# A change to a kernel

A Trainium2 kernel in Tile. Each change is traced through the code before it is run; then its result is given, and at the end why.

## The inputs

From the reference program:

~~~python
D_MODEL = 2048
BATCH = 1
SEQ = 256
DEPTH = 1
D_RNN = 2048
RNN_BLOCKS = 16
RNN_BLOCK_W = D_RNN // RNN_BLOCKS
CONV_W = 4
LRU_C = 8.0
HEAD_DIM = 128
HEADS_PER_GROUP = 8
DILATED_GROUPS = ((128, 1), (512, 4), (2048, 16))
N_GROUPS = len(DILATED_GROUPS)
N_ATTN_HEADS = N_GROUPS * HEADS_PER_GROUP
D_QKV = N_ATTN_HEADS * HEAD_DIM
D_ATTN_OUT = HEADS_PER_GROUP * HEAD_DIM
ATTN_BLOCK = 128
ROPE_THETA = 500000.0
ROT_DIM = HEAD_DIM // 4
NORM_EPS = 1e-6
SPLIT_SIZES = (D_RNN, D_RNN, D_QKV, D_QKV, D_QKV, D_ATTN_OUT, D_MODEL, D_MODEL)
D_IN_TOTAL = 2 * D_RNN + 3 * D_QKV + D_ATTN_OUT + 2 * D_MODEL
kernel_name = "hybrid_rglru_dilated_attn_block"
_drawn_inputs = setup_inputs
def setup_inputs(seed: int = 0) -> dict:
    key = jax.random.key(seed)
    ks = jax.random.split(key, 16)
    f32 = jnp.float32
    nrm = lambda k, shape, scale: jax.random.normal(k, shape, f32) * scale
    u = jax.random.uniform(ks[8], (DEPTH, D_RNN), f32, 0.9, 0.999)
    s = u ** (1.0 / LRU_C)
    lru_lambda = jnp.log(s) - jnp.log1p(-s)
    return {
        "x": jax.random.normal(ks[0], (BATCH, SEQ, D_MODEL), f32),
        "ln_pre_g": 1.0 + nrm(ks[1], (DEPTH, D_MODEL), 0.02),
        "w_in": nrm(ks[2], (DEPTH, D_MODEL, D_IN_TOTAL), D_MODEL ** -0.5),
        "conv_w": nrm(ks[3], (DEPTH, CONV_W, D_RNN), CONV_W ** -0.5),
        "conv_b": nrm(ks[4], (DEPTH, D_RNN), 0.02),
        "w_rg": nrm(ks[5], (DEPTH, RNN_BLOCKS, RNN_BLOCK_W, RNN_BLOCK_W), RNN_BLOCK_W ** -0.5),
        "b_rg": nrm(ks[6], (DEPTH, D_RNN), 0.02),
        "w_ig": nrm(ks[7], (DEPTH, RNN_BLOCKS, RNN_BLOCK_W, RNN_BLOCK_W), RNN_BLOCK_W ** -0.5),
        "b_ig": nrm(ks[9], (DEPTH, D_RNN), 0.02),
        "lru_lambda": lru_lambda,
        "w_rnn_out": nrm(ks[10], (DEPTH, D_RNN, D_MODEL), D_RNN ** -0.5),
        "w_attn_out": nrm(ks[11], (DEPTH, D_ATTN_OUT, D_MODEL), D_ATTN_OUT ** -0.5),
        "w_o": nrm(ks[12], (DEPTH, D_MODEL, D_MODEL), D_MODEL ** -0.5),
        "ln_post_g": 1.0 + nrm(ks[13], (DEPTH, D_MODEL), 0.02),
    }
def setup_inputs(seed=0):
    import zlib
    import numpy as np
    out = dict(_drawn_inputs(seed))
    spreads = {}
    factors = {'b_rg': 8.0, 'b_ig': 8.0, 'ln_post_g': 3.925}
    for name, (base, spread) in spreads.items():
        noise = np.random.default_rng([zlib.crc32(name.encode()), seed]).standard_normal(out[name].shape)
        drawn = base * np.exp(spread * noise) if base else spread * noise
        out[name] = __import__('jax').numpy.asarray(drawn.astype(out[name].dtype))
    for name, factor in factors.items():
        out[name] = (out[name] * factor).astype(out[name].dtype)
    return out
~~~

## The kernel

This version passes the check below. Lines that stand in the diff are not repeated here, as marked.

~~~python
import math
from contextlib import ExitStack
import concourse.bass as bass
import concourse.tile as tile
from concourse import mybir
from concourse._compat import with_exitstack
F32 = mybir.dt.float32
F32R = mybir.dt.float32r
AF = mybir.ActivationFunctionType
ALU = mybir.AluOpType
AX = mybir.AxisListType
P = 128
D = 2048
S = 256
NK = D // P
GRP = 512
HD = 128
NH = 8
NG = 3
ROT = 32
EPS = 1e-6
SCALE = HD ** -0.5
OFF_RX = 0
OFF_RG = 2048
OFF_Q = 4096
OFF_K = OFF_Q + 3072
OFF_V = OFF_K + 3072
OFF_AG = OFF_V + 3072
OFF_GR = OFF_AG + 1024
OFF_GA = OFF_GR + 2048
CW, CB, BR, BI, LAM, GP = 0, 4, 5, 6, 7, 8
NPAR = 9
# ... lines 33 to 39 stand in the diff
                                          mybir.EngineType.Pool}))
    const = ctx.enter_context(tc.tile_pool(name="const", bufs=1))
    big = ctx.enter_context(tc.tile_pool(name="big", bufs=1))
    raw = ctx.enter_context(tc.tile_pool(name="raw", bufs=3))
    spl = ctx.enter_context(tc.tile_pool(name="spl", bufs=4))
# ... lines 45 to 57 stand in the diff
        for t in range(2):
            nc.vector.transpose(tr[:, t].rearrange("p e n -> p (e n)"), srcs[t])
        d4 = dst.rearrange("p (t b n) -> p t b n", t=2, b=4)
        for b in range(4):
            yield 1.0
            for e in range(4):
                nc.sync.dma_start(d4[e * 32:(e + 1) * 32, :, b, :], tr[b * 32:(b + 1) * 32, :, e, :])
    def split_turned(t, name):
        h, l = bigt(f"{name}h", F32R), bigt(f"{name}l", F32R)
        src, h4, l4 = (a.rearrange(f"p ({o}) -> p u c i", u=8, c=4, i=32)
# ... lines 68 to 73 stand in the diff
    def tick():
        now[0] += 1
        heavy = True
        for job in list(jobs):
            if job[0] <= now[0] and (heavy or job[2]):
                heavy = heavy and job[2]
                step(job)
    def step(job):
        try:
            d = next(job[1])
            job[2] = isinstance(d, float)
            job[0] = now[0] + int(d)
        except StopIteration:
            jobs.remove(job)
    def spawn(gen):
        job = [now[0], gen, False]
        jobs.append(job)
        step(job)
    def finish_jobs():
        while jobs:
            tick()
    ones = const.tile([P, P], F32, name="ones")
    nc.gpsimd.memset(ones, 1.0)
    first = const.tile([P, 1], F32, name="first")
    nc.scalar.activation(first, ones[:, 0:1], AF.Copy)
    warm = ps_aux.tile([P, GRP], F32, name="warm", tag="aux")
    for _ in range(WARM):
# ... lines 101 to 107 stand in the diff
            nc.sync.dma_start(par_sb, par)
# ... lines 109 to 129 stand in the diff
            c0 = g * 1024 + half * GRP
            plan += [(w_in, OFF_Q + c0, NK, f"q{g}{half}"), (w_in, OFF_K + c0, NK, f"k{g}{half}")]
        plan += [(w_in, OFF_V + g * 1024 + half * GRP, NK, f"v{g}{half}") for g in range(NG)]
        plan.append((w_in, OFF_AG + half * GRP, NK, f"ag{half}"))
    plan += [(w_in, OFF_GA + j * GRP, NK, f"ga{j}") for j in range(4)]
    for j in range(4):
        plan += [(w_in, OFF_RX + j * GRP, NK, f"rx{j}"), (w_in, OFF_RG + j * GRP, NK, f"rg{j}")]
        if j < 2:
            plan += [(w_attn_out, jj * GRP, 8, f"ao{jj}") for jj in (2 * j, 2 * j + 1)]
        elif j == 2:
            plan.append((w_in, OFF_GR, NK, "gr0"))
    plan += [(w_in, OFF_GR + j * GRP, NK, f"gr{j}") for j in range(1, 4)]
    plan += [(w_rnn_out, j * GRP, NK, f"ro{j}") for j in range(4)]
    plan += [(w_o, j * GRP, range(3), f"o{j}") for j in range(2)] + [(w_o, j * GRP, [3], f"o{j}") for j in range(2)]
    plan += [(w_o, j * GRP, NK, f"o{j}") for j in range(2, 4)]
    def raw_stream():
        first = True
        for w, col0, nk, tag in plan:
            for kq in range(nk // 4) if isinstance(nk, int) else nk:
                t = raw.tile([P, 4, GRP], F32, name=f"raw_{tag}_{kq}", tag="raw")
                n = 4 if not first else 1 if kq == 0 else 2
                xs = load_x(kq, n) if first else iter(())
                for k0 in range(0, 4, n):
                    if n > 1:
                        next(xs, None)
                    r0 = (kq * 4 + k0) * P
                    nc.sync.dma_start(t[:, k0:k0 + n, :], w[r0:r0 + n * P, col0:col0 + GRP]
                                      .rearrange("(k p) n -> p k n", p=P))
                    if n == 1:
                        next(xs)
                yield tag, kq * 4, n, t, xs
            first = False
    def weight_stream():
        raws, queue = raw_stream(), []
        while True:
            while len(queue) < 3:
                r = next(raws, None)
                if r is None:
                    break
                queue.append(r)
            if not queue:
                return
            tag, kk0, n, t, xs = queue[0]
            for k in range(0, 4, 2):
                h = spl.tile([P, 2, GRP], F32R, name=f"wh_{tag}_{kk0 + k}", tag="wh")
                l = spl.tile([P, 2, GRP], F32R, name=f"wl_{tag}_{kk0 + k}", tag="wl")
                m = min(n, 2)
                for i in range(0, 2, m):
                    if m == 2:
                        next(xs, None)
                    src = t[:, k + i:k + i + m, :]
                    nc.scalar.activation(h[:, i:i + m, :], src, AF.Copy)
                    nc.vector.tensor_tensor(l[:, i:i + m, :], src, h[:, i:i + m, :].bitcast(F32), op=ALU.subtract)
                    if m == 1:
                        next(xs)
                if k == 2:
                    queue.pop(0)
                    for r in raws:
                        queue.append(r)
                        break
                yield tag, kk0 + k, [(h[:, kk, :], l[:, kk, :]) for kk in range(2)]
    stream = weight_stream()
    ready = []
    def next_pair(tag):
        while len(ready) <= AHEAD:
            p = next(stream, None)
            if p is None:
                break
            ready.append(p)
        p = ready.pop(0)
        assert p[0] == tag
        return p[1], p[2]
    def mm_tok(acc, t, k, lh, ll, wh, wl, nk):
        ts = slice(t * P, (t + 1) * P)
        acc = acc[t] if isinstance(acc, list) else acc[:, t, :]
# ... lines 205 to 211 stand in the diff
            k0, pair = next_pair(tag)
# ... lines 213 to 256 stand in the diff
        lam = par_sb[:, LAM, :]
        e, z, z2, acc = (sp[:, i, :] for i in range(4))
        yield 3
        nc.vector.tensor_scalar(z, lam, -1.0, None, op0=ALU.mult)
        nc.vector.tensor_tensor(z, z, lam, op=ALU.max)
        nc.scalar.activation(e, z, AF.Exp, scale=-1.0)
        yield 1
        nc.vector.tensor_scalar(z, e, 2.0, None, op0=ALU.add)
        nc.vector.reciprocal(z, z)
        nc.vector.tensor_tensor(z, z, e, op=ALU.mult)
        nc.vector.tensor_tensor(z2, z, z, op=ALU.mult)
        nc.vector.tensor_scalar(acc, z2, 1.0 / 19, 1.0 / 17, op0=ALU.mult, op1=ALU.add)
        for n in (15, 13, 11, 9, 7, 5, 3, 1):
            nc.vector.tensor_tensor(acc, acc, z2, op=ALU.mult)
            nc.vector.tensor_scalar(acc, acc, 1.0 / n, None, op0=ALU.add)
            if n % 4 == 3:
                yield 2
        nc.vector.tensor_tensor(acc, acc, z, op=ALU.mult)
# ... lines 275 to 284 stand in the diff
        for i, w in enumerate((w_rg, w_ig)):
            nc.sync.dma_start(gw[:, i * 512:(i + 1) * 512].rearrange("p (n d) -> p n d", d=P),
# ... lines 287 to 303 stand in the diff
        yield 1
        xch, xcl = split(xc, f"xc{j}")
        yield 2
        rt, it = bigt(f"rt{j}"), bigt(f"it{j}")
        for c in range(4):
            if c:
                yield 1
            n = j * 4 + c
            cs = slice(c * S, (c + 1) * S)
            pg = ps_aux.tile([P, 2, S], F32, name=f"pg{n}", tag="aux")
            for i in range(2):
                ws = slice((i * 4 + c) * P, (i * 4 + c + 1) * P)
                nc.tensor.matmul(pg[:, i, :], gwh[:, ws], xch[:, cs], start=(i == 0), stop=False, skip_group_check=True)
                nc.tensor.matmul(pg[:, i, :], gwh[:, ws], xcl[:, cs], start=False, stop=False, skip_group_check=True)
# ... lines 318 to 324 stand in the diff
            if c == 2:
                yield 2
            n = j * 4 + c
# ... lines 328 to 334 stand in the diff
        nc.scalar.activation(th, th, AF.Sqrt, scale=-1.0)
        yield 2
        nc.vector.tensor_tensor(it, it, th, op=ALU.mult)
        yield 1
        h = bigt(f"h{j}")
        hsv[j] = h
        for c in range(4):
            cs = slice(c * S, (c + 1) * S)
# ... lines 343 to 363 stand in the diff
    qkv = {}
    def qk_group(kind, g, half, acc):
        tr = bigt(f"{kind}T{g}{half}")
        hf = ROT // 2
        rs = []
        for t in range(2):
            if t:
                yield 1
            r = work.tile([P, 4, 4, 32], F32, name=f"{kind}r{g}{half}{t}", tag="rope")
            nc.scalar.activation(r.rearrange("p e h j -> p h e j"), acc[:, t, :].rearrange("p (h e j) -> p h e j", h=4, e=4),
                                 AF.Copy, scale=rstd[:, t:t + 1])
            m = work.tile([P, 2, 4, ROT], F32, name=f"{kind}m{g}{half}{t}", tag="ropem")
            rot = r[:, 0]
            cosb = trig_sb[:, t, 0, :].unsqueeze(1).to_broadcast([P, 4, ROT])
            nc.vector.tensor_tensor(m[:, 0], rot, cosb, op=ALU.mult)
            for o in range(2):
                sn = trig_sb[:, t, 1, o * hf:(o + 1) * hf].unsqueeze(1).to_broadcast([P, 4, hf])
                nc.vector.tensor_tensor(m[:, 1, :, o * hf:(o + 1) * hf], rot[:, :, (1 - o) * hf:(2 - o) * hf], sn,
                                        op=ALU.mult)
            nc.vector.tensor_tensor(rot, m[:, 0], m[:, 1], op=ALU.add)
            rs.append(r.rearrange("p e h j -> p (e h j)"))
        yield from turn(tr, rs, f"{kind}{g}{half}")
        yield 5
        if g == 0:
# ... lines 388 to 394 stand in the diff
    def v_group(g, half, acc):
        v = bigt(f"v{g}{half}")
        v4 = v.rearrange("p (t h d) -> p t h d", t=2, d=HD)
        for t in range(2):
            nc.scalar.activation(v4[:, t].rearrange("p h d -> p (h d)"), acc[:, t, :], AF.Copy,
                                 scale=rstd[:, t:t + 1])
        qkv["v", g, half] = v4
    sgate = {}
    def attn_gate(half, acc):
        z = bigt(f"agz{half}")
        sg = bigt(f"ags{half}")
        z3, s3 = (a.rearrange("p (t n) -> p t n", n=GRP) for a in (z, sg))
        for t in range(2):
            nc.scalar.activation(z3[:, t], acc[:, t, :], AF.Copy, scale=rstd[:, t:t + 1])
            nc.scalar.activation(s3[:, t], acc[:, t, :], AF.Sigmoid, scale=rstd[:, t:t + 1])
        nc.vector.tensor_tensor(z, z, sg, op=ALU.mult)
        sgate[half] = z3
    prob, rden = {}, {}
    def scores(half, hh):
        h = half * 4 + hh
        while ("k", 2, half) not in qkv or ("q", 2, half) not in qkv:
            yield 1
        rden[h] = const.tile([P, 2, 4], F32, name=f"rd{h}")
        (qh, ql), (kh, kl) = qkv["q", 0, half], qkv["k", 0, half]
        exs = []
        for t in range(2):
            if t:
                yield 1
            ts = slice(t * P, (t + 1) * P)
            st = rden[h][:, t]
            ss = ps_aux.tile([P, GRP], F32, name=f"ss{h}{t}", tag="aux")
            nc.tensor.matmul(ss[:, :S], qh[:, hh, ts], kh[:, hh, :], start=True, stop=False)
            nc.tensor.matmul(ss[:, :S], qh[:, hh, ts], kl[:, hh, :], start=False, stop=False)
            nc.tensor.matmul(ss[:, :S], ql[:, hh, ts], kh[:, hh, :], start=False, stop=True)
            for g in (1, 2):
                nc.tensor.matmul(ss[:, (g + 1) * P:(g + 2) * P], qkv["q", g, half][:, hh, ts],
                                 qkv["k", g, half][:, t, :, hh, :], start=True, stop=True)
            sm = work.tile([P, GRP], F32, name=f"sm{h}{t}", tag="sm")
            nc.vector.tensor_tensor_reduce(out=sm, in0=ss, in1=mask_sb[:, t], scale=1.0, scalar=-3e38, op0=ALU.add,
                                           op1=ALU.max, accum_out=st[:, 0:1])
            nc.vector.tensor_scalar(st[:, 1:2], st[:, 0:1], -SCALE, None, op0=ALU.mult)
            ex = work.tile([P, GRP], F32, name=f"ex{h}{t}", tag="ex")
            nc.scalar.activation(ex.rearrange("p (e c j) -> p c e j", e=4, c=4),
                                 sm.rearrange("p (c e j) -> p c e j", c=4, e=4),
                                 AF.Exp, bias=st[:, 1:2], scale=SCALE, accum_out=st[:, 2:3])
            exs.append(ex)
        yield 1
        nc.vector.reciprocal(rden[h][:, :, 3:4], rden[h][:, :, 2:3])
        pt = bigt(f"pt{h}")
        yield from turn(pt, exs, f"p{h}")
# ... lines 445 to 452 stand in the diff
        h = half * 4 + hh
        if hh == 0:
            og[half] = [work.tile([P, 4, 4, 32], F32, name=f"og{half}{t}", tag="og") for t in range(2)]
        oo = ps_aux.tile([P, GRP], F32, name=f"oo{h}", tag="aux")
        for t in range(2):
            ts = slice(t * P, (t + 1) * P)
            for c, (g, kt) in enumerate(((0, 0), (0, 1), (1, t), (2, t))):
                nc.tensor.matmul(oo[:, ts], prob[h][:, t, c, :], qkv["v", g, half][:, kt, hh, :],
                                 start=(c == 0 and t == 0), stop=(c == 3), skip_group_check=True)
        for t in range(2):
            ts = slice(t * P, (t + 1) * P)
            nc.vector.scalar_tensor_tensor(og[half][t][:, :, hh, :], oo[:, ts].rearrange("p (e j) -> p e j", e=4),
                                           rden[h][:, t, 3:4],
                                           sgate[half][:, t, hh * HD:(hh + 1) * HD].rearrange("p (e j) -> p e j", e=4),
                                           op0=ALU.mult, op1=ALU.mult)
        if hh == 3:
            yield 1
# ... lines 470 to 476 stand in the diff
        yield n
        yield from gen
    for half in range(2):
        for g in range(NG):
            if half == 0 and g == 0:
                spawn(norm_stats("q", proj_tok(xh, xl, NK, "q00")))
                nc.sync.dma_start(trig_sb, trig)
                nc.sync.dma_start(mask_sb, masks)
                spawn(qk_group("k", g, half, proj_tok(xh, xl, NK, "k00")))
            else:
                spawn(qk_group("q", g, half, proj_tok(xh, xl, NK, f"q{g}{half}")))
# ... lines 488 to 507 stand in the diff
        for t in range(2):
            nc.vector.tensor_tensor(ya[j][:, t], acc[:, t, :], ya[j][:, t], op=ALU.mult)
# ... lines 510 to 517 stand in the diff
        elif j == 2:
            gr.append(gate(0, "gr"))
    for j in range(1, 4):
        gr.append(gate(j, "gr"))
    finish_jobs()
    mh, ml = {}, {}
    def merge(j, acc):
        m3, mt, ms = gr[j], bigt(f"mt{j}"), []
        for t in range(2):
            if t:
                yield 1
            nc.vector.tensor_tensor(m3[:, t], acc[:, t, :], m3[:, t], op=ALU.mult)
            m = work.tile([P, GRP], F32, name=f"m{j}{t}", tag="ex")
            nc.vector.tensor_tensor(m.rearrange("p (e c j) -> p c e j", e=4, c=4), *(
                a[:, t].rearrange("p (c e j) -> p c e j", c=4, e=4) for a in (m3, ya[j])), op=ALU.add)
            ms.append(m)
        yield from turn(mt, ms, f"m{j}")
        yield 3
        h, l = split_turned(mt, f"m{j}")
        for c in range(4):
            mh[j * 4 + c], ml[j * 4 + c] = (a[:, c * S:(c + 1) * S] for a in (h, l))
    gp = [bigt(f"gp{i}") for i in range(2)]
    xres = [[bigt(f"xres{t}{i}") for i in range(2)] for t in range(2)]
    def load_last():
        for i in range(2):
            nc.sync.dma_start(gp[i], g_post[i * 1024:(i + 1) * 1024].partition_broadcast(P))
# ... lines 544 to 550 stand in the diff
    spawn(after(2, load_last()))
    y = [[bigt(f"y{t}{i}") for i in range(2)] for t in range(2)]
    fin = const.tile([P, 2, 8], F32, name="fin")
    def square(j, t, acc):
        s2 = work.tile([P, GRP], F32, name=f"sq{j}{t}", tag="sm")
        nc.scalar.activation(s2, acc, AF.Square, accum_out=fin[:, t, j:j + 1])
    def gain(j, t, acc):
        cs = slice((j % 2) * GRP, (j % 2 + 1) * GRP)
        nc.vector.tensor_tensor(y[t][j // 2][:, cs], acc, gp[j // 2][:, cs], op=ALU.mult)
    def last(t, acc):
        f = fin[:, t]
        square(3, t, acc)
        nc.scalar.activation(f[:, 5:6], f[:, 3:4], AF.Sqrt, bias=f[:, 4:5], scale=1.0 / D)
        nc.vector.reciprocal(f[:, 6:7], f[:, 5:6])
        hw = GRP // 2
        for j, c0, c1 in ((1, 0, hw), (1, hw, GRP), (0, 0, GRP), (2, 0, GRP), (3, 0, GRP)):
            if j == 3:
                gain(3, t, acc)
            cs = slice((j % 2) * GRP + c0, (j % 2) * GRP + c1)
            yj, xj = y[t][j // 2][:, cs], xres[t][j // 2][:, cs]
            if j == 0:
                nc.scalar.activation(yj, yj, AF.Copy, scale=f[:, 6:7])
                nc.gpsimd.tensor_tensor(yj, yj, xj, op=ALU.add)
            else:
                nc.vector.scalar_tensor_tensor(yj, yj, f[:, 6:7], xj, op0=ALU.mult, op1=ALU.add)
        for j, c0, c1 in ((1, 0, hw), (1, hw, GRP), (2, 0, GRP), (0, 0, GRP), (3, 0, GRP)):
            cs = slice((j % 2) * GRP + c0, (j % 2) * GRP + c1)
            nc.sync.dma_start(out[t * P:(t + 1) * P, j * GRP + c0:j * GRP + c1], y[t][j // 2][:, cs])
    accs = [proj_tok(mh, ml, NK, f"o{j}", steps=6) for j in range(2)]
    for j in range(3):
        acc = proj_tok(mh, ml, NK, f"o{j}", *((accs[j], 2) if j < 2 else ()))
        for t in range(2):
            square(j, t, acc[:, t, :])
            gain(j, t, acc[:, t, :])
    finish_jobs()
    for t in range(2):
        nc.vector.tensor_reduce(fin[:, t, 4:5], fin[:, t, 0:3], axis=AX.X, op=ALU.add)
        nc.vector.tensor_scalar(fin[:, t, 4:5], fin[:, t, 4:5], 1.0 / D, EPS, op0=ALU.mult, op1=ALU.add)
    acc = [ps_aux.tile([P, GRP], F32, name=f"acc_o3{t}", tag="aux") for t in range(2)]
    held = []
    for i in range(NK // 2):
        k0, pair = next_pair("o3")
        if i < NK // 4:
            for kk, (wh, wl) in enumerate(pair):
                for t in range(2):
                    mm_tok(acc, t, k0 + kk, mh, ml, wh, wl, NK)
        else:
            held.append((k0, pair))
    for t in range(2):
        for k0, pair in held:
# ... lines 601 to 611 stand in the diff
        own = tok[t * P:(t + 1) * P][None, :]
        d0 = q - tok[None, :]
        d1 = q - own
        masks[t, :, :S][(d0 >= 0) & (d0 <= 128)] = 0.0
        masks[t, :, S:S + P][(d1 >= 0) & (d1 % 4 == 0) & (d1 <= 512)] = 0.0
        masks[t, :, S + P:][(d1 >= 0) & (d1 % 16 == 0) & (d1 <= 2048)] = 0.0
    half = ROT // 2
    inv = np.exp(np.float32(-math.log(500000.0)) * np.arange(half, dtype=np.float32) * np.float32(2.0 / ROT))
    ang = tok.astype(np.float32)[:, None] * inv[None, :].astype(np.float32)
    cos, sin = np.cos(ang), np.sin(ang)
    trig = np.stack([np.concatenate([cos, cos], 1), np.concatenate([-sin, sin], 1)], 1).astype(np.float32)
    trig = trig.reshape(2, P, 2, ROT).transpose(1, 0, 2, 3)
    return np.ascontiguousarray(masks.transpose(1, 0, 2)), np.ascontiguousarray(trig)
def kernel(x, ln_pre_g, w_in, conv_w, conv_b, w_rg, b_rg, w_ig, b_ig, lru_lambda,
           w_rnn_out, w_attn_out, w_o, ln_post_g):
    import numpy as np
# ... lines 628 to 640 stand in the diff
    nc = bacc.Bacc("TRN2", target_bir_lowering=False, num_devices=1)
    arrays, args = {}, []
    for name in _INS:
        a = np.ascontiguousarray(given[name])
        arrays[f"in_{name}_dram"] = a
        args.append(nc.dram_tensor(f"in_{name}_dram", a.shape, mybir.dt.from_np(a.dtype), kind="ExternalInput").ap())
    args.append(nc.dram_tensor("out_0_dram", (S, D), F32, kind="ExternalOutput").ap())
    with tile.TileContext(nc, schedule_with_timeline_sim=True) as tc:
# ... lines 649 to 652 stand in the diff
~~~

## The check

Each version is built for the chip and then run in the instruction-level simulator with its race detector on. The run must end, and the outputs must be finite and agree with the reference within bounds. A version can fail by a data race, a semaphore race, a deadlock, NaN or inf, wrong values, a read of memory that it has not written, or a refusal by the build. The simulator fills memory that was never written with NaN and refuses most reads of bytes that still belong to an earlier tile. Tile gives a tile its slot at its first write; tiles of one tag take their slots in the order in which the code first writes them, while other ready work may be reordered; a deadlock over slots is found when the kernel is built.

## Change 1, to the kernel above

~~~diff
--- before.py
+++ after.py
@@ -33,7 +33,7 @@
 WARM = 11
 AHEAD = 3
 @with_exitstack
-def hybrid_block(ctx: ExitStack, tc: tile.TileContext, x, xt, par, g_post, w_in, w_rg, w_ig,
+def hybrid_block(ctx: ExitStack, tc: tile.TileContext, xc_rows, xct, xn_rows, xnt, par, g_post, w_in, w_rg, w_ig,
                  w_rnn_out, w_attn_out, w_o, masks, trig, out):
     nc = tc.nc
     ctx.enter_context(tc.manual_schedule(engines={mybir.EngineType.SP, mybir.EngineType.PE, mybir.EngineType.Activation, mybir.EngineType.DVE,
@@ -45,13 +45,13 @@
     work = ctx.enter_context(tc.tile_pool(name="work", bufs=2))
     ps_acc = ctx.enter_context(tc.tile_pool(name="ps_acc", bufs=2, space=bass.MemoryType.PSUM))
     ps_aux = ctx.enter_context(tc.tile_pool(name="ps_aux", bufs=4, space=bass.MemoryType.PSUM))
-    NBIG = 28
+    NBIG = 29
     def bigt(name, dt=F32):
         return big.tile([P, 1024], dt, name=name, tag="big", bufs=NBIG)
-    def split(src, name, eng=None):
+    def split(src, name):
         h, l = bigt(f"{name}h", F32R), bigt(f"{name}l", F32R)
         nc.scalar.activation(h, src, AF.Copy)
-        (eng or nc.vector).tensor_tensor(l, src, h.bitcast(F32), op=ALU.subtract)
+        nc.vector.tensor_tensor(l, src, h.bitcast(F32), op=ALU.subtract)
         return h, l
     def turn(dst, srcs, name):
         tr = work.tile([P, 2, 4, P], F32, name=f"tr{name}", tag="turn")
@@ -68,6 +68,14 @@
                        for a, o in ((t, "u c i"), (h, "c u i"), (l, "c u i")))
         nc.scalar.activation(h4, src, AF.Copy)
         nc.vector.tensor_tensor(l4, src, h4.bitcast(F32), op=ALU.subtract)
+        return h, l
+    def split_in_time(t, name):
+        h, l = bigt(f"{name}h", F32R), bigt(f"{name}l", F32R)
+        s5 = t.rearrange("p (r w c i) -> p w c r i", r=4, w=2, c=4, i=32)
+        h5, l5 = (a.rearrange("p (c w i r) -> p w c r i", r=4, w=2, c=4, i=32) for a in (h, l))
+        for w in range(2):
+            nc.scalar.activation(h5[:, w], s5[:, w], AF.Copy)
+            nc.vector.tensor_tensor(l5[:, w], s5[:, w], h5[:, w].bitcast(F32), op=ALU.subtract)
         return h, l
     jobs = []
     now = [0]
@@ -101,7 +109,11 @@
         nc.tensor.matmul(warm[:, 0:P], ones, ones, start=True, stop=True)
     par_sb = const.tile([P, NPAR, NK], F32, name="par_sb")
     xh, xl = [], []
-    sq = [bigt("sq0"), bigt("sq1")]
+    def split_x(t, h, l, q, k):
+        s = slice(k * S, (k + 1) * S)
+        gk = par_sb[:, GP, q * 4 + k:q * 4 + k + 1]
+        nc.scalar.activation(h[:, s], t[:, s], AF.Copy, scale=gk)
+        nc.vector.scalar_tensor_tensor(l[:, s], t[:, s], gk, h[:, s].bitcast(F32), op0=ALU.mult, op1=ALU.subtract)
     def load_x(q, n):
         t, h, l = bigt(f"xr{q}"), bigt(f"xh{q}", F32R), bigt(f"xl{q}", F32R)
         if q == 0:
@@ -109,21 +121,36 @@
         for k0 in range(0, 4, n):
             r0 = q * 512 + k0 * P
             nc.sync.dma_start(t[:, k0 * S:(k0 + n) * S].rearrange("p (k n) -> p k n", n=S),
-                              xt[r0:r0 + n * P, :].rearrange("(k p) n -> p k n", p=P))
+                              xct[r0:r0 + n * P, :].rearrange("(k p) n -> p k n", p=P))
             yield
         for k in range(4):
             s = slice(k * S, (k + 1) * S)
-            gk = par_sb[:, GP, q * 4 + k:q * 4 + k + 1]
-            nc.scalar.activation(h[:, s], t[:, s], AF.Copy, scale=gk)
-            nc.vector.scalar_tensor_tensor(l[:, s], t[:, s], gk, h[:, s].bitcast(F32), op0=ALU.mult, op1=ALU.subtract)
+            split_x(t, h, l, q, k)
             xh.append(h[:, s])
             xl.append(l[:, s])
-            if k == 3:
-                nc.gpsimd.tensor_tensor(sq[min(q, 1)], t, t, op=ALU.mult)
-                if q:
-                    nc.gpsimd.tensor_tensor(sq[0], sq[0], sq[1], op=ALU.add)
             if (k + 1) % n == 0 or n == 4:
                 yield
+    nh, nl = [], []
+    def load_in_time():
+        ts = [bigt(f"xnr{q}") for q in range(2)]
+        def fetch(q):
+            nc.sync.dma_start(ts[q].rearrange("p (k n) -> p k n", n=S),
+                              xnt[q * 512:(q + 1) * 512, :].rearrange("(k p) n -> p k n", p=P))
+        fetch(0)
+        yield
+        fetch(1)
+        yield
+        for q in range(4):
+            h, l = bigt(f"nh{q}", F32R), bigt(f"nl{q}", F32R)
+            if q >= 2:
+                ts.append(bigt(f"xnr{q}"))
+                fetch(q)
+            for k in range(4):
+                split_x(ts[q], h, l, q, k)
+                nh.append(h[:, k * S:(k + 1) * S])
+                nl.append(l[:, k * S:(k + 1) * S])
+                if k % 2:
+                    yield
     plan = []
     for half in range(2):
         for g in range(NG):
@@ -205,7 +232,7 @@
         nc.tensor.matmul(acc, lh[k][:, ts], wh, start=(k == 0), stop=False)
         nc.tensor.matmul(acc, lh[k][:, ts], wl, start=False, stop=False)
         nc.tensor.matmul(acc, ll[k][:, ts], wh, start=False, stop=(k == nk - 1))
-    def proj_tok(lh, ll, nk, tag, acc=None, steps=None):
+    def proj_tok(lh, ll, nk, tag, acc=None, steps=None, along=iter(())):
         if acc is None:
             acc = ps_acc.tile([P, 2, GRP], F32, name=f"acc_{tag}", tag="acc")
         for _ in range(steps or nk // 2):
@@ -213,44 +240,30 @@
             for kk, (wh, wl) in enumerate(pair):
                 for t in range(2):
                     mm_tok(acc, t, k0 + kk, lh, ll, wh, wl, nk)
-            tick()
-        return acc
-    def proj_chan(tag):
-        acc = ps_acc.tile([P, 4, S], F32, name=f"acc_{tag}", tag="acc")
-        for _ in range(NK // 2):
-            k0, pair = next_pair(tag)
-            for kk, (wh, wl) in enumerate(pair):
-                k = k0 + kk
-                for c in range(4):
-                    cs = slice(c * P, (c + 1) * P)
-                    nc.tensor.matmul(acc[:, c, :], wh[:, cs], xh[k], start=(k == 0 and c % 2 == 0),
-                                     stop=False, skip_group_check=True)
-                    nc.tensor.matmul(acc[:, c, :], wh[:, cs], xl[k], start=False, stop=False,
-                                     skip_group_check=True)
-                    nc.tensor.matmul(acc[:, c, :], wl[:, cs], xh[k], start=False, stop=(k == NK - 1),
-                                     skip_group_check=True)
+            next(along, None)
             tick()
         return acc
     mask_sb = const.tile([P, 2, GRP], F32, name="mask_sb")
     trig_sb = const.tile([P, 2, 2, ROT], F32, name="trig_sb")
     rstd = const.tile([P, 2], F32, name="rstd")
-    rstd_bc = const.tile([P, S], F32, name="rstd_bc")
+    rstd_t = const.tile([P, 2], F32, name="rstd_t")
+    def row_stats(dst, rows, name):
+        ss = const.tile([P, 2, 2], F32, name=f"ss{name}")
+        xs = [[bigt(f"xs{name}{t}{i}") for i in range(2)] for t in range(2)]
+        for t in range(2):
+            for i in range(2):
+                nc.sync.dma_start(xs[t][i], rows[t * P:(t + 1) * P, i * 1024:(i + 1) * 1024])
+        yield 2
+        for t in range(2):
+            for i in range(2):
+                nc.scalar.activation(xs[t][i], xs[t][i], AF.Square, accum_out=ss[:, t, i:i + 1])
+                yield 1
+        nc.vector.tensor_reduce(dst, ss, axis=AX.X, op=ALU.add)
+        nc.vector.tensor_scalar(dst, dst, 1.0 / D, EPS, op0=ALU.mult, op1=ALU.add)
+        nc.scalar.activation(dst, dst, AF.Sqrt)
+        nc.vector.reciprocal(dst, dst)
     def norm_stats(kind, acc):
-        s = sq[0]
-        nc.gpsimd.tensor_tensor(s[:, 0:512], s[:, 0:512], s[:, 512:1024], op=ALU.add)
-        nc.gpsimd.tensor_tensor(s[:, 0:256], s[:, 0:256], s[:, 256:512], op=ALU.add)
-        yield 5
-        pb = ps_aux.tile([P, 512], F32, name="pb", tag="aux")
-        nc.tensor.matmul(pb[:, 0:S], ones, s[:, 0:S], start=True, stop=True)
-        for t in range(2):
-            nc.tensor.matmul(pb[:, S + t:S + t + 1], s[:, t * P:(t + 1) * P], ones[:, 0:1], start=False, stop=True,
-                             skip_group_check=True)
-        for dst, src in ((rstd_bc, pb[:, 0:S]), (rstd, pb[:, S:S + 2])):
-            nc.vector.tensor_scalar(dst, src, 1.0 / D, EPS, op0=ALU.mult, op1=ALU.add)
-        for dst in (rstd_bc, rstd):
-            nc.scalar.activation(dst, dst, AF.Sqrt)
-            nc.vector.reciprocal(dst, dst)
-        yield 1
+        yield from row_stats(rstd, xc_rows, "c")
         yield from qk_group(kind, 0, 0, acc)
     sp = const.tile([P, 4, NK], F32, name="sp")
     def softplus():
@@ -275,10 +288,6 @@
         nc.vector.tensor_scalar(e, lam, -1.0, 0.0, op0=ALU.mult, op1=ALU.max)
         nc.vector.scalar_tensor_tensor(e, acc, 2.0, e, op0=ALU.mult, op1=ALU.add)
         nc.vector.tensor_scalar(e, e, -8.0, None, op0=ALU.mult)
-    def natural(ap):
-        return ap.rearrange("p (l q r) -> p r q l", l=16, q=4, r=4)
-    def classes(ap):
-        return ap.rearrange("p (r q l) -> p r q l", l=16, q=4, r=4)
     hsv = {}
     def load_gates(j):
         gw = bigt(f"gw{j}")
@@ -287,17 +296,26 @@
                               w[j * 4:j * 4 + 4].rearrange("n c d -> c n d"))
         return gw
     def rnn_front(j, acc, gw, nsp):
-        u, xc = bigt(f"u{j}"), bigt(f"xc{j}")
-        for c in range(4):
-            cs = slice(c * S, (c + 1) * S)
-            nc.vector.tensor_tensor(natural(u[:, cs]), classes(acc[:, c, :]), classes(rstd_bc), op=ALU.mult)
-        gwh, gwl = split(gw, f"gw{j}", nc.gpsimd)
+        us = []
+        for t in range(2):
+            if t:
+                yield 1
+            r = work.tile([P, 4, 4, 32], F32, name=f"ur{j}{t}", tag="rope")
+            nc.scalar.activation(r.rearrange("p e n j -> p n e j"), acc[:, t, :].rearrange("p (n e j) -> p n e j", n=4, e=4),
+                                 AF.Copy, scale=rstd_t[:, t:t + 1])
+            us.append(r.rearrange("p e n j -> p (e n j)"))
+        ut, u, xc = bigt(f"ut{j}"), bigt(f"u{j}"), bigt(f"xc{j}")
+        yield from turn(ut, us, f"u{j}")
+        yield 1
+        gwh, gwl = split(gw, f"gw{j}")
+        yield 3
+        nc.scalar.activation(u.rearrange("p (n v i) -> p v n i", n=4, v=8), ut.rearrange("p (v n i) -> p v n i", v=8, n=4), AF.Copy)
         for c in range(4):
             yield 1
             n, c0 = j * 4 + c, c * S
             def pp(i):
                 return par_sb[:, i, n:n + 1]
-            nc.gpsimd.tensor_scalar(xc[:, c0:c0 + S], u[:, c0:c0 + S], pp(CW + 3), pp(CB), op0=ALU.mult, op1=ALU.add)
+            nc.scalar.activation(xc[:, c0:c0 + S], u[:, c0:c0 + S], AF.Identity, scale=pp(CW + 3), bias=pp(CB))
             for back in (1, 2, 3):
                 nc.vector.scalar_tensor_tensor(xc[:, c0 + back:c0 + S], u[:, c0:c0 + S - back], pp(CW + 3 - back),
                                                xc[:, c0 + back:c0 + S], op0=ALU.mult, op1=ALU.add)
@@ -318,7 +336,7 @@
                 nc.tensor.matmul(pg[:, i, :], gwl[:, ws], xch[:, cs], start=False, stop=True, skip_group_check=True)
             nc.scalar.activation(rt[:, cs], pg[:, 0, :], AF.Sigmoid, bias=par_sb[:, BR, n:n + 1])
             nc.scalar.activation(it[:, cs], pg[:, 1, :], AF.Sigmoid, bias=par_sb[:, BI, n:n + 1])
-        nc.gpsimd.tensor_tensor(it, it, xc, op=ALU.mult)
+        nc.vector.tensor_tensor(it, it, xc, op=ALU.mult)
         yield 1
         a, th = bigt(f"a{j}"), bigt(f"th{j}")
         for c in range(4):
@@ -328,7 +346,7 @@
             cs = slice(c * S, (c + 1) * S)
             nc.scalar.activation(a[:, cs], rt[:, cs], AF.Exp, scale=nsp[:, n:n + 1])
             nc.scalar.activation(th[:, cs], rt[:, cs], AF.Tanh, scale=nsp[:, n:n + 1])
-        nc.gpsimd.tensor_tensor(rt, a, a, op=ALU.mult)
+        nc.scalar.activation(rt, a, AF.Square)
         yield 2
         nc.vector.scalar_tensor_tensor(th, rt, 1.0, th, op0=ALU.add, op1=ALU.mult)
         yield 1
@@ -343,21 +361,29 @@
             nc.vector.tensor_tensor_scan(h[:, cs], a[:, cs], it[:, cs], 0.0, ALU.mult, ALU.add)
     rnn_h, rnn_l = {}, {}
     def rnn_back(j, acc):
-        z = bigt(f"z{j}")
-        z4 = z.rearrange("p (c n) -> p c n", n=S)
-        nc.vector.tensor_tensor(z4, acc, rstd_bc.unsqueeze(1).to_broadcast([P, 4, S]), op=ALU.mult)
-        sg = bigt(f"sg{j}")
-        nc.scalar.activation(sg, z, AF.Sigmoid)
-        nc.gpsimd.tensor_tensor(z, z, sg, op=ALU.mult)
-        yield 2
+        zs = []
+        for t in range(2):
+            if t:
+                yield 1
+            z = work.tile([P, 4, 4, 32], F32, name=f"zr{j}{t}", tag="rope")
+            sg = work.tile([P, 4, 4, 32], F32, name=f"sg{j}{t}", tag="ex")
+            src = acc[:, t, :].rearrange("p (n e j) -> p n e j", n=4, e=4)
+            for o, f in ((z, AF.Copy), (sg, AF.Sigmoid)):
+                nc.scalar.activation(o.rearrange("p e n j -> p n e j"), src, f, scale=rstd_t[:, t:t + 1])
+            z, sg = (o.rearrange("p e n j -> p (e n j)") for o in (z, sg))
+            nc.vector.tensor_tensor(z, z, sg, op=ALU.mult)
+            zs.append(z)
+        zt = bigt(f"zt{j}")
+        yield from turn(zt, zs, f"z{j}")
+        yield 3
         while j not in hsv:
             yield 1
         yield 1
-        for c in range(4):
-            cs = slice(c * S, (c + 1) * S)
-            nc.vector.tensor_tensor(classes(z[:, cs]), classes(z[:, cs]), natural(hsv[j][:, cs]), op=ALU.mult)
-        yield 1
-        h, l = split(z, f"rn{j}", nc.gpsimd)
+        z = bigt(f"z{j}")
+        z4, h4 = (o.rearrange("p (n v i) -> p n v i", n=4, v=8) for o in (z, hsv[j]))
+        nc.vector.tensor_tensor(z4, zt.rearrange("p (v n i) -> p n v i", v=8, n=4), h4, op=ALU.mult)
+        yield 1
+        h, l = split(z, f"rn{j}")
         for c in range(4):
             rnn_h[j * 4 + c] = h[:, c * S:(c + 1) * S]
             rnn_l[j * 4 + c] = l[:, c * S:(c + 1) * S]
@@ -388,7 +414,7 @@
             qkv[kind, g, half] = tuple(a.rearrange("p (c n) -> p c n", c=4) for a in split_turned(tr, f"{kind}s{half}"))
         elif kind == "q":
             q = bigt(f"qc{g}{half}")
-            nc.gpsimd.tensor_copy(q.rearrange("p (h u i) -> p u h i", h=4, u=8), tr.rearrange("p (u h i) -> p u h i", u=8, h=4))
+            nc.scalar.activation(q.rearrange("p (h u i) -> p u h i", h=4, u=8), tr.rearrange("p (u h i) -> p u h i", u=8, h=4), AF.Copy)
             qkv[kind, g, half] = q.rearrange("p (h n) -> p h n", h=4)
         else:
             qkv[kind, g, half] = tr.rearrange("p (t b h i) -> p t b h i", t=2, b=4, h=4)
@@ -445,8 +471,8 @@
         yield 3
         prob[h] = bigt(f"pr{h}").rearrange("p (t c n) -> p t c n", t=2, c=4)
         for t in range(2):
-            nc.gpsimd.tensor_copy(prob[h][:, t].rearrange("p c (b i) -> p b c i", b=4),
-                                  pt[:, t * GRP:(t + 1) * GRP].rearrange("p (b c i) -> p b c i", b=4, c=4))
+            nc.scalar.activation(prob[h][:, t].rearrange("p c (b i) -> p b c i", b=4),
+                                 pt[:, t * GRP:(t + 1) * GRP].rearrange("p (b c i) -> p b c i", b=4, c=4), AF.Copy)
     aoh, aol = {}, {}
     og = {}
     def weighted(half, hh):
@@ -470,7 +496,7 @@
             ot = bigt(f"ot{half}")
             yield from turn(ot, [o.rearrange("p e h j -> p (e h j)") for o in og[half]], f"o{half}")
             yield 3
-            h, l = split_turned(ot, f"at{half}")
+            h, l = split_in_time(ot, f"at{half}")
             for c in range(4):
                 aoh[half * 4 + c], aol[half * 4 + c] = (a[:, c * S:(c + 1) * S] for a in (h, l))
     def after(n, gen):
@@ -488,20 +514,23 @@
                 spawn(qk_group("k", g, half, proj_tok(xh, xl, NK, f"k{g}{half}")))
         for hh in range(4):
             spawn(after(3, scores(half, hh)))
+        if half:
+            spawn(row_stats(rstd_t, xn_rows, "t"))
         for g in range(NG):
             v_group(g, half, proj_tok(xh, xl, NK, f"v{g}{half}"))
-        attn_gate(half, proj_tok(xh, xl, NK, f"ag{half}"))
+        x2 = load_in_time() if half else iter(())
+        attn_gate(half, proj_tok(xh, xl, NK, f"ag{half}", along=x2))
         for hh in range(4):
             spawn(after(2, weighted(half, hh)))
-    def gate(j, nm):
-        acc = proj_tok(xh, xl, NK, f"{nm}{j}")
+    def gate(j, nm, along=iter(())):
+        acc = proj_tok(nh, nl, NK, f"{nm}{j}", along=along)
         s = bigt(f"{nm}{j}").rearrange("p (t n) -> p t n", n=GRP)
         for t in range(2):
-            nc.scalar.activation(s[:, t], acc[:, t, :], AF.Sigmoid, scale=rstd[:, t:t + 1])
+            nc.scalar.activation(s[:, t], acc[:, t, :], AF.Sigmoid, scale=rstd_t[:, t:t + 1])
         return s
     nsp = sp[:, 0, :]
     spawn(after(2, softplus()))
-    ya = [gate(j, "ga") for j in range(4)]
+    ya = [gate(j, "ga", x2) for j in range(4)]
     finish_jobs()
     def y_attn(j):
         acc = proj_tok(aoh, aol, 8, f"ao{j}")
@@ -510,8 +539,8 @@
     gr = []
     for j in range(4):
         gw = load_gates(j)
-        spawn(rnn_front(j, proj_chan(f"rx{j}"), gw, nsp))
-        spawn(rnn_back(j, proj_chan(f"rg{j}")))
+        spawn(rnn_front(j, proj_tok(nh, nl, NK, f"rx{j}"), gw, nsp))
+        spawn(rnn_back(j, proj_tok(nh, nl, NK, f"rg{j}")))
         if j < 2:
             y_attn(2 * j)
             y_attn(2 * j + 1)
@@ -544,7 +573,7 @@
             yield 5
         for t in range(2):
             for i in range(2):
-                nc.sync.dma_start(xres[t][i], x[t * P:(t + 1) * P, i * 1024:(i + 1) * 1024])
+                nc.sync.dma_start(xres[t][i], xn_rows[t * P:(t + 1) * P, i * 1024:(i + 1) * 1024])
                 yield 4
     for j in range(4):
         spawn(merge(j, proj_tok(rnn_h, rnn_l, NK, f"ro{j}")))
@@ -601,11 +630,11 @@
             for kk, (wh, wl) in enumerate(pair):
                 mm_tok(acc, t, k0 + kk, mh, ml, wh, wl, NK)
         last(t, acc[t])
-_INS = ["x", "xt", "par", "g_post", "w_in", "w_rg", "w_ig", "w_rnn_out", "w_attn_out", "w_o", "masks", "trig"]
+_INS = ["xc_rows", "xct", "xn_rows", "xnt", "par", "g_post", "w_in", "w_rg", "w_ig", "w_rnn_out", "w_attn_out", "w_o", "masks", "trig"]
 def _constants():
     import numpy as np
     n = np.arange(S)
-    tok = (n // 64) + 4 * ((n % 64) // 16) + 16 * (n % 16)
+    tok = (n // 64) + 4 * (n % 64)
     masks = np.full((2, P, GRP), -1e30, np.float32)
     for t in range(2):
         q = tok[t * P:(t + 1) * P][:, None]
@@ -628,13 +657,14 @@
     import concourse.bacc as bacc
     from concourse.bass_utils import run_bass_kernel_spmd as run
     x = np.asarray(x)
-    xp = np.ascontiguousarray(x[0].reshape(16, 4, 4, D).transpose(2, 1, 0, 3).reshape(S, D))
+    xn = x[0]
+    xp = np.ascontiguousarray(xn.reshape(64, 4, D).transpose(1, 0, 2).reshape(S, D))
     rows = [np.asarray(conv_w)[0], np.asarray(conv_b), np.asarray(b_rg), np.asarray(b_ig),
             np.asarray(lru_lambda), np.asarray(ln_pre_g)]
     par = np.concatenate(rows, 0).reshape(NPAR, NK, P).transpose(2, 0, 1)
     masks, trig = _constants()
     given = {
-        "x": xp, "xt": xp.T, "par": par, "g_post": np.asarray(ln_post_g)[0], "w_in": np.asarray(w_in)[0],
+        "xc_rows": xp, "xct": xp.T, "xn_rows": xn, "xnt": xn.T, "par": par, "g_post": np.asarray(ln_post_g)[0], "w_in": np.asarray(w_in)[0],
         "w_rg": np.asarray(w_rg)[0], "w_ig": np.asarray(w_ig)[0], "w_rnn_out": np.asarray(w_rnn_out)[0],
         "w_attn_out": np.asarray(w_attn_out)[0], "w_o": np.asarray(w_o)[0], "masks": masks, "trig": trig,
     }
@@ -649,4 +679,4 @@
         hybrid_block(tc, *args)
     r = run(nc, [arrays], core_ids=[0])
     got = r.results[0]["out_0_dram"]
-    return np.ascontiguousarray(got.reshape(4, 4, 16, D).transpose(2, 1, 0, 3)).reshape(1, S, D)
+    return got.reshape(1, S, D)
~~~

### Trace

1. The diff, hunk by hunk.
 - Signature and `_INS`: `x, xt` become `xc_rows, xct, xn_rows, xnt`.
 - `NBIG` goes from 28 to 29; `split` loses `eng`.
 - `split_in_time` is new: big tag, 3 free dims.
 - `load_x` loses `sq`; `split_x` and `load_in_time` are new, with lists `nh`, `nl`.
 - `proj_tok` gains `along`; `proj_chan` is removed.
 - `row_stats` is new, writing `rstd` and `rstd_t`; `rstd_bc` is removed.
 - `rnn_front` and `rnn_back` now read token-major `acc` in two jobs' steps and use tags "rope", "ex", "turn", big.
 - Pool work moves to ACT and DVE.
 - Gates use `nh`, `rstd_t`; `xres` reads `xn_rows`.
 - `tok`, `xp` and the output order change.

2. Host order. `xp` row r*64+l is token 4l+r, and `tok = (n // 64) + 4 * (n % 64)` gives the same. Row tile t holds residues 2t and 2t+1 mod 4, so groups 1 and 2 need only their own tile. The `_INS` order equals the signature. Closed.

3. `split_in_time`. `turn` leaves column (u, c, i) for token row u*32+i. With u = 2r+w, the row is r*64+w*32+i, which is token r+4(w*32+i). The destination `(c w i r)` puts it at c*256+w*128+4i+r, the natural column. The value is right.

4. Space, in bytes per partition. big 29*4096 = 118784; raw 24576; spl 32768; work (4096+2048+1024+2048+2048+2048)*2 = 26624; const about 6432 (mask 4096, par 576, ones 512, trig 512, sp 256, the rest small). The sum is 209184, against about 208 KiB, the usable size in the Trainium skill's SBUF page. It fits.

5. Is `nh[k]` filled before use? `load_in_time` yields 10 times. The 8 steps of `ag1` perform two fetches, then k = 0..11. `ga0` steps 0 and 1 add 12..15, and k = 12 is first read at step 6. Closed by `next(along, None)`.

6. Is `rstd` written before its reads? `norm_stats` is spawned at tick 8, squares run at 10 to 13, and the result comes at 14 with the first read of `acc_q00`. t=1 follows at 15. The `k00` group starts at 16. Closed.

7. Is `rstd_t` written before `ga0`'s sigmoid? Take T=0 at the spawn of `row_stats(rstd_t, ...)`. `tick` admits one heavy step, older jobs first. `q21` takes 2, score 0 waits through 3 to 9, `k21` finishes at 10, and scores take 11 to 24 (with prob copies at 20 and 23). Squares fall at 25, 27, 28, 29 and the final step at 30. `ga0` reads after 40. Closed.

8. Big slots there. Up to tick 21: 8 (xh, xl) + 2 (at0) + 8 (q, k) + 4 (xs) + 2 (v) + 3 (pt, pr) = 27, below 29. At 22 the eight q/k tiles end. Closed.

9. Layout of `rnn_front`: `turn` gives (v n i), the copy gives (n v i), so each chunk n is in natural time. The conv taps and scan then run over natural columns, and `rnn_back` multiplies `zt` and `hsv[j]` in the same order. Closed.

10. When is `acc` released? In `rnn_front` the read is now `acc[:, t, :]` with `if t: yield 1` between the two. `ps_acc` has `bufs=2`. Can the second read be delayed? `if job[0] <= now[0] and (heavy or job[2])` lets an older heavy job take the tick, and `while j not in hsv: yield 1` is itself a heavy step every time it runs. Count ticks from 0 after `finish_jobs()`.
 - j=0: rx0 ends at 8, front0 t0 at 8, t1 at 9, four float steps 10 to 13, gate weights 14, u copy 17. back0 t0 at 16.
 - front0 takes 17 to 22, so back0 t1 runs at 23. The `ao0` and `ao1` accumulators share the other slot in turn.
 - front0 then takes 24 to 28, 30, 32, 33, 35, 36 (`hsv[0]` set). back0 takes 31, 34, 37, 38, 39.

11. j=1: rx1 ends at 32 and front1 t0 runs there. Its t1 is due at 33 but 33 to 39 are all taken by front0 or back0, so it runs at 40, the last tick of rg1. `acc_rx1` is free just before `acc_ao2` is first written. back1 t0 is at 40, t1 at 41. No cycle for j=1.

12. j=2 starts at 48. front1: lights 41 to 44, gate weights 45, u 48, conv 49 to 52, split 53, gates 55 to 58, then 59, 61, 63, 64, 66, scans 67. back1: lights 42 to 45, due 48, so it spins at 54, 60, 62, 65, then 68, 69, 70. rx2 ends at 56, where front2 t0 runs. Its t1 is due at 57. Ticks 57, 58, 59, 61, 63, 64 belong to front1 and 60, 62 to back1; then 65 back1, 66, 67 front1, 68 to 70 back1. front2 t1 runs at tick 71.

13. rg2 ends at 64: `acc_rg2` is the second slot, and back2 reads only its t=0 half on spawning; its t=1 read comes after front2's in the list. So at 64 both `ps_acc` slots are held. Next in code is `gr.append(gate(0, "gr"))`, whose `acc_gr0` needs a slot. The first release is `acc_rx2`, through the ACT copy of tick 71, which stands after step 6 of gr0 in ACT's code order.

14. Can ACT reach that copy while PE waits? `next_pair` keeps four pairs alive (`while len(ready) <= AHEAD`, AHEAD = 3, then a pop), and `spl` has `bufs=4`. At gr0 step 0, pairs 0 to 3 fill the four "wh" slots. At step 1 the next `nc.scalar.activation(h[:, i:i + m, :], src, AF.Copy)` needs pair 0's slot, which is released only by the gr0 step-0 matmuls. Those are waiting for `acc_gr0`. ACT is listed in `manual_schedule`, so its stream follows the code, and the Trainium skill's PSUM page calls the ScalarE queue strict FIFO. The tick-71 copy stays behind the blocked split. The cycle is: PE gr0 matmul → `acc_rx2` release → ACT copy t=1 → ACT split of pair 4 → PE gr0 matmul.

15. Is the "rope" tag a second cycle? `ur20` and `zr20` hold both slots when `ur21` is wanted. The transpose of `srcs[0]` on DVE reads only `ur20` and can release it without `ur21`, so that closes by itself.

16. Weighing. Layouts, space, big slots and both statistics hold. The accumulator cycle of j=2 comes from fixed tick counts, so it is present on every schedule that keeps the code order of PE and ACT, and nothing found comes before it. The forecast is a deadlock over slots, found when the kernel is built.

Verdict before the run: it deadlocks (chance of passing: 7 in 100).

### Result

The version deadlocked.

~~~text
DeadlockException: Deadlock detected!
Tile acc_gr0_5981 (needed by I-5988, InstMatmult from kernel.py::232) is waiting for a slot of tag 'acc' of pool 'ps_acc' (bufs=2); all of that tag's slots are held by acc_rg2_5807, acc_rx2_5628.
Tile wh_gr0_8_6000 (needed by I-6002, InstActivation from kernel.py::208) is waiting for a slot of tag 'wh' of pool 'spl' (bufs=4); all of that tag's slots are held by wh_gr0_0_5924, wh_gr0_2_5940, wh_gr0_4_5959, wh_gr0_6_5982.
Tile raw_rx3_1_6021 (needed by I-6022, InstDMACopy from kernel.py::183) is waiting for a slot of tag 'raw' of pool 'raw' (bufs=3); all of that tag's slots are held by raw_gr0_2_5905, raw_gr0_3_5944, raw_rx3_0_5986.
If the tiles on a line above must be live at the same time, raise bufs= for their tag or give some of them another tag.
  line 678, in kernel: with tile.TileContext(nc, schedule_with_timeline_sim=True) as tc:
~~~

## Trying a fix

Steps 12 to 14 found it: `acc_gr0` waits on `acc_rg2` and `acc_rx2`, whose t=1 reads come late, while `wh_gr0_8` stops ACT behind pairs 0, 2, 4 and 6. `raw_rx3_1` follows. Both halves must be read at the spawn, in `rnn_front` and `rnn_back` alike.

~~~diff
--- before.py
+++ after.py
@@ -299,6 +299,4 @@
         us = []
         for t in range(2):
-            if t:
-                yield 1
             r = work.tile([P, 4, 4, 32], F32, name=f"ur{j}{t}", tag="rope")
             nc.scalar.activation(r.rearrange("p e n j -> p n e j"), acc[:, t, :].rearrange("p (n e j) -> p n e j", n=4, e=4),
@@ -364,6 +362,4 @@
         zs = []
         for t in range(2):
-            if t:
-                yield 1
             z = work.tile([P, 4, 4, 32], F32, name=f"zr{j}{t}", tag="rope")
             sg = work.tile([P, 4, 4, 32], F32, name=f"sg{j}{t}", tag="ex")
~~~

Each spawn now reads its whole accumulator before the next projection. The "rope" and "turn" slots come free through transposes and DMAs that stand earlier in code. Recounted, the big tag peaks at 28 of 29 at ticks 101 to 104: `nh` and `nl` 8, `ya` 4, `rnn_h` and `rnn_l` 6, gates 2, `zt3` 1, front3 7. That margin of one and the values are the remaining risk. Chance of passing: 83 in 100.

The patched version passed the check.

The patched version passed, and its outputs agreed with the reference; it was not run on a chip. For the check, the patch cures the fault. It gives up spreading the two halves over two ticks. "Must be read at the spawn" is stricter than the cause requires: a read needs only to stand, in ACT's order, before the split that the waiting matmuls hold up. The t=1 reads of j=1 ran at ticks 40 and 41, one of them after its spawn by eight ticks, and made no deadlock. The run does not show whether the edit to `rnn_back` is needed as well as the one to `rnn_front`. `merge` and `qk_group` keep the same `if t: yield 1` pattern and passed unchanged. The cause's "pairs 0, 2, 4 and 6" are the offsets in the tile names; the pairs are 0 to 3. The pass does not measure the big-tag peak of 28.

## Why change 1 failed

The rule is that a slot's last reader has to stand, in its own engine's order, before any instruction that the slot's next writer holds up. The ordered streams come from `manual_schedule` in the code, and the message confirms the wait. Before change 1, `rnn_front` and `rnn_back` made their printed reads of `acc` in the spawning step, before any yield.

On a chip. The build stops while the instructions are being ordered, so no program exists and nothing reaches a chip.

The trace in hindsight. The forecast of a deadlock was right, and steps 10 to 14 decided it: the tick table recounts to 71 for front2's second read and to 64 for the end of rg2. The space sum 209184 also recounts, with small const tiles padded to 32 bytes. The first result simulated nothing, but it shows that the scheduler got as far as `acc_gr0` without an earlier slot deadlock, which supports step 8. The patched version then ran to the end with right values, which bears out the layouts of steps 2, 3 and 9 and the order of writes and reads in steps 5 to 7. Step 15's "rope" case was not tested alone: the message lists no such tile, and in the patched version both halves are transposed in the spawning step.

To carry over. When a change splits the reads of a PSUM accumulator across yields of a cooperative job queue, count the tick at which the last read really runs behind older jobs and their spin steps. Compare it with the point where the next accumulator needs the slot and with how far the engine making that read can get before it blocks on the waiting matmuls.
